# A change to a kernel

A Trainium2 kernel in Tile for eight cores. Each change is traced through the code before it is run; then its result is given, and at the end why.

## The inputs

From the reference program:

~~~python
D_MODEL = 1024
BATCH = 1
SEQ = 512
DEPTH = 1
HEAD_DIM = 64
ATTN_HEADS = 8
DILATION_GROUPS = ((128, 1), (512, 4), (2048, 16))
N_GROUPS = len(DILATION_GROUPS)
ATTN_WIDTH = ATTN_HEADS * HEAD_DIM
QKV_WIDTH = N_GROUPS * ATTN_WIDTH
BLOCK = 128
ROPE_THETA = 10000.0
NEG_INF = -1e30
SSM_GROUP = 16
SSM_GROUPS = 32
SSM_WIDTH = SSM_GROUP * SSM_GROUPS
SSM_STATE = 64
DT_MIN = 1e-3
DT_MAX = 1e-1
N_BRANCH = 2
IN_WIDTH = 3 * QKV_WIDTH + SSM_WIDTH + N_BRANCH * D_MODEL
D_FF = -(-(8 * D_MODEL) // (3 * 256)) * 256
DN_ALPHA = (2.0 * DEPTH) ** 0.25
DN_BETA = (8.0 * DEPTH) ** -0.25
LN_EPS = 1e-5
kernel_name = "dilated_attn_s5_gated_hybrid_deepnorm"
~~~

The reference program's inputs, by name, type and shape, before any split over the cores:

~~~text
x: bfloat16 [1, 512, 1024]
w_in: bfloat16 [1, 1024, 7168]
b_gate: bfloat16 [1, 2, 1024]
w_attn_br: bfloat16 [1, 512, 1024]
w_ssm_br: bfloat16 [1, 512, 1024]
w_out: bfloat16 [1, 1024, 1024]
ssm_a_re: bfloat16 [1, 32, 64]
ssm_a_im: bfloat16 [1, 32, 64]
ssm_log_dt: bfloat16 [1, 32]
ssm_b_re: bfloat16 [1, 32, 64, 16]
ssm_b_im: bfloat16 [1, 32, 64, 16]
ssm_c_re: bfloat16 [1, 32, 16, 64]
ssm_c_im: bfloat16 [1, 32, 16, 64]
ssm_d: bfloat16 [1, 512]
w_glu: bfloat16 [1, 512, 1024]
ln1_g: bfloat16 [1, 1024]
ln1_b: bfloat16 [1, 1024]
w_ff_gate: bfloat16 [1, 1024, 2816]
w_ff_up: bfloat16 [1, 1024, 2816]
w_ff_down: bfloat16 [1, 2816, 1024]
ln2_g: bfloat16 [1, 1024]
ln2_b: bfloat16 [1, 1024]
~~~

## The kernel

This version passes the check below.

~~~python
import math
import ml_dtypes
import numpy as np
import concourse.bass as bass
from concourse import mybir
from concourse.libnrt import PhysicalAddress, get_dma_mask_from_physical, logical_to_physical_core_id
BF = mybir.dt.bfloat16
F32 = mybir.dt.float32
ALU = mybir.AluOpType
ACT = mybir.ActivationFunctionType
AX = mybir.AxisListType
ALL8 = ("core_a", "core_b", "hbm")
GROUPS = [list(range(8))]
ALPHA = 2.0 ** 0.25
EPS = 1e-5
BIG = 1e30
def input_shard_spec():
    return {
        "ssm_a_re": (None, ALL8, None),
        "ssm_a_im": (None, ALL8, None),
        "ssm_log_dt": (None, ALL8),
        "ssm_b_re": (None, ALL8, None, None),
        "ssm_b_im": (None, ALL8, None, None),
        "ssm_c_re": (None, ALL8, None, None),
        "ssm_c_im": (None, ALL8, None, None),
        "ssm_d": (None, ALL8),
        "b_gate": (None, "core_a", ("core_b", "hbm")),
        "w_ff_gate": (None, None, ALL8),
        "w_ff_up": (None, None, ALL8),
        "w_ff_down": (None, ALL8, None),
    }
ORDERED = {mybir.EngineType.PE, mybir.EngineType.SP, mybir.EngineType.Pool, mybir.EngineType.Activation, mybir.EngineType.DVE}
def _constants():
    eye = np.eye(128, dtype=np.float32)
    rot = np.zeros((128, 128), np.float32)
    for m in range(128):
        b, d = divmod(m, 64)
        if d < 32:
            rot[b * 64 + d + 32, m] = -1.0
        else:
            rot[b * 64 + d - 32, m] = 1.0
    n = np.arange(128)
    causal = n[None, :] <= n[:, None]
    m1 = np.where(causal, 0.0, BIG)
    m2 = np.where(causal & (n[None, :] % 4 == n[:, None] % 4), 0.0, BIG)
    jm = np.zeros((128, 128), np.float32)
    for p in range(64):
        jm[64 + p, p] = 1.0
        jm[p, 64 + p] = -1.0
    f = 10000.0 ** (-np.arange(32, dtype=np.float32) / 32)
    tok = (4 * n[None, :] + np.arange(4)[:, None]).reshape(512).astype(np.float32)
    ang = tok[None, :] * f[np.arange(128) % 32][:, None]
    ones = np.full((128, 128), 1.0 / 1024, np.float32)
    half = (np.arange(128) >= 64).astype(np.float32)[:, None]
    small = np.zeros((128, 138), np.float32)
    small[:, 0:128] = np.arange(1, 129)
    small[:, 128:137] = [0, 1, 2, 3, 4, 3, 2, 1, 0]
    small[:, 137:138] = 2 * half - 1
    c16 = np.concatenate(
        [eye, small, -0.125 * eye, -0.125 * rot, rot, np.cos(ang), np.sin(ang), m1, m2, jm, ones], axis=1
    ).astype(ml_dtypes.bfloat16)
    pair = (1.0 / 1024) * (n[:, None] % 64 == n[None, :] % 64).astype(np.float32)
    return c16, pair
def kernel(tc, ins, outs):
    nc = tc.nc
    E = mybir.EngineType
    c16_np, pair_np = _constants()
    c16_d = nc.inline_tensor(c16_np, name="c16")
    pair_d = nc.inline_tensor(pair_np, name="pair")
    with tc.sbuf_pool(name="sb", bufs=1) as P:
        with tc.manual_schedule(engines=ORDERED):
            _body(tc, ins, outs, P, c16_d, pair_d, c16_np.shape[1])
def _body(tc, ins, outs, P, c16_d, pair_d, NC16):
    nc = tc.nc
    PS_ = tc.psum_pool(name="ps", bufs=1)
    PS = PS_.__enter__()
    out = outs[0]
    v, sc, gp, pe, sp = nc.vector, nc.scalar, nc.gpsimd, nc.tensor, nc.sync
    def bank(shape, dt=F32):
        return PS.tile(shape, dt, tag="b", bufs=4, name="bk")
    def wide(shape, dt=F32):
        return PS.tile(shape, dt, tag="s", bufs=2, name="wd")
    f = lambda shape, name, dt=F32: P.tile(shape, dt, name=name)
    c16 = f([128, NC16], "c16s", BF)
    x = ins["x"][0].rearrange("(n r) d -> r n d", r=4)
    xn = P.tile([128, 4, 1024], BF, name="xn", tag="A")
    sp.dma_start(out=c16[:, 0:266], in_=c16_d[:, 0:266])
    ident = c16[:, 0:128]
    idx, idx9, nsgn = c16[:, 128:256], c16[:, 256:265], c16[:, 265:266]
    C0 = 266
    iq, rq, rk = c16[:, C0 : C0 + 128], c16[:, C0 + 128 : C0 + 256], c16[:, C0 + 256 : C0 + 384]
    cosT, sinT = c16[:, C0 + 384 : C0 + 896], c16[:, C0 + 896 : C0 + 1408]
    m12 = c16[:, C0 + 1408 : C0 + 1664]
    jm, ones = c16[:, C0 + 1664 : C0 + 1792], c16[:, C0 + 1792 : C0 + 1920]
    ldt = f([128, 4], "ldt", BF)
    par = f([128, 2, 4], "par", BF)
    for t in range(4):
        sp.dma_start(out=xn[:, t, :], in_=x[t])
    pid = sp.partition_id()
    gp.dma_start(out=ldt[:], in_=ins["ssm_log_dt"][0:1, :].broadcast_to([128, 4]))
    for i, nm in enumerate(("ssm_a_re", "ssm_a_im")):
        for h in range(2):
            gp.dma_start(out=par[h * 64 : h * 64 + 64, i, :], in_=ins[nm][0].rearrange("g p -> p g"))
    msk = P.tile([128, 4, 768], BF, name="msk", tag="F")
    msk4 = msk[:, :, 0:512].rearrange("p r (s n) -> p r s n", s=4)
    gp.memset(msk[:, :, 0:512], 0.0)
    rows = f([18, 128], "rows", BF)
    bst = f([128, 2, 4, 16], "bst", BF)
    cn = f([64, 2, 2, 64], "cn", BF)
    dvb = f([64, 4], "dvb", BF)
    pidg = gp.partition_id()
    w_in = ins["w_in"][0].rearrange("(k p) f -> p k f", p=128)
    win = P.tile([128, 8, 896], BF, name="win", tag="win")
    wu, wv, wg = win[:, :, 576:640], win[:, :, 384:576], win[:, :, 640:896]
    col = lambda base, g: bass.ds(pid * 64 + base + g * 512, 64)
    def winc(lo, base, g):
        sp.dma_start(out=win[:, :, lo : lo + 64], in_=w_in[:, :, col(base, g)])
    def bload(h, i):
        hs = slice(h * 64, h * 64 + 64)
        nm = ("ssm_b_re", "ssm_b_im")[h ^ i]
        sp.dma_start(out=bst[hs, i], in_=ins[nm][0].rearrange("g p h -> p g h"))
    def cload(i):
        nm = ("ssm_c_re", "ssm_c_im")[i]
        sp.dma_start(out=cn[:, i], in_=ins[nm][0].rearrange("g h p -> (g h) p").unsqueeze(1).broadcast_to([64, 2, 64]))
    def dload(s_):
        sp.dma_start(out=dvb[s_ * 16 : s_ * 16 + 16], in_=ins["ssm_d"][0].rearrange("(g h) -> h g", h=16))
    sp.dma_start(out=wu, in_=w_in[:, :, bass.ds(pid * 64 + 4608, 64)])
    winc(0, 0, 0)
    winc(64, 0, 1)
    for i in range(2):
        for h in range(2):
            bload(h, i)
    winc(128, 1536, 0)
    winc(192, 1536, 1)
    cload(0)
    sp.dma_start(out=c16[:, 266:NC16], in_=c16_d[:, 266:NC16])
    cload(1)
    winc(256, 0, 2)
    sp.dma_start(out=rows[0:8], in_=ins["ln1_g"][0].rearrange("(k p) -> k p", p=128))
    winc(320, 1536, 2)
    sp.dma_start(out=rows[8:16], in_=ins["ln1_b"][0].rearrange("(k p) -> k p", p=128))
    winc(384, 3072, 0)
    sp.dma_start(out=rows[16:18], in_=ins["b_gate"][0, 0].rearrange("(j p) -> j p", p=128))
    winc(448, 3072, 1)
    dload(0)
    dload(1)
    winc(512, 3072, 2)
    dload(2)
    dload(3)
    sp.dma_start(out=wg, in_=w_in[:, :, bass.ds(pid * 256 + 5120, 256)])
    wag = f([128, 8, 1024], "wag", BF)
    sp.dma_start(out=wag[0:64], in_=ins["w_attn_br"][0].rearrange("(R c) f -> c R f", c=64))
    sp.dma_start(out=wag[64:128], in_=ins["w_glu"][0].rearrange("(R c) f -> c R f", c=64))
    wss = f([128, 4, 1024], "wss", BF)
    sp.dma_start(out=wss[:], in_=ins["w_ssm_br"][0].rearrange("(k p) f -> p k f", p=128))
    wo = f([128, 8, 1024], "wo", BF)
    wod = ins["w_out"][0].rearrange("(k p) f -> p k f", p=128)
    for i in range(2):
        sp.dma_start(out=wo[:, i * 4 : i * 4 + 4], in_=wod[:, i * 4 : i * 4 + 4])
    wdd = ins["w_ff_down"][0]
    gb2 = f([128, 2, 512], "gb2", BF)
    pair = f([128, 128], "pair")
    caz = f([128, 4, 128], "caz", BF)
    bz = f([128, 4, 176], "bz", BF)
    zr = f([128, 2, 4, 128], "zr", BF)
    wz = f([128, 512], "wz", BF)
    v.memset(wz[:], 0.0)
    ps_w = bank([128, 512])
    for _ in range(7):
        pe.matmul(ps_w[:], wz[:, 0:128], wz[:], start=True, stop=True)
    v.memset(zr[:, :, :, 0:1], 0.0)
    v.memset(caz[:, :, 0:48], 0.0)
    v.memset(bz[:], 0.0)
    yr = f([128, 8, 64], "yr", BF)
    ar = f([64, 8, 64], "ar", BF)
    gr = f([128, 8, 2, 64], "gr", BF)
    ha = f([128, 4, 8, 2, 64], "ha", BF)
    sg = f([128, 8, 64], "sg")
    PIECES = ((0, 1), (2,), (3,))
    pr = [f([128, 8, len(ms), 2, 64], "pr%d" % i, BF) for i, ms in enumerate(PIECES)]
    oall = f([128, 2, 8, 256], "oall", BF)
    v.memset(oall[:], 0.0)
    dsts = [yr[64:128], ar[:], gr[:], ha[:], sg[:], *[p[:] for p in pr], oall[:]]
    with tc.collective(replica_groups=GROUPS, shared_outs=dsts, sems=14) as cc:
        sems = iter(cc.sems)
        def exchange(dst, src, pattern):
            kind = "repeat" if "S" not in pattern.split("->")[0] else "rearrange"
            s = next(sems)
            cc.remote_dma_broadcast_einops(dst, src, remote_sem=s, **{kind: pattern})
            cc.wait_inc(s, 16, acquire=[dst])
        A2A = "R p S f -> S p R f"
        flat = lambda t: t.rearrange("p a b -> p (a b)")
        xT = f([128, 8, 512], "xT", BF)
        def xt(t):
            pst = bank([128, 8, 128], BF)
            for k in range(8):
                pe.transpose(pst[:, k, :], xn[:, t, k * 128 : (k + 1) * 128], ident)
            dst = xT[:, :, t * 128 : (t + 1) * 128]
            if t % 2 == 0:
                v.tensor_copy(dst, pst[:])
            else:
                sc.copy(dst, pst[:])
        MAGIC = 12582912.0
        def frac_(dst, src, tmp, e=v):
            e.tensor_scalar(tmp, src, MAGIC, -MAGIC, ALU.add, ALU.add)
            e.tensor_tensor(dst, src, tmp, ALU.subtract)
        b4 = lambda ap, n: ap.unsqueeze(2).broadcast_to([128, 4, n])
        i4 = idx.unsqueeze(1).broadcast_to([128, 4, 128])
        i9 = idx9.unsqueeze(1).broadcast_to([128, 4, 9])
        TWO_PI = 6.2831845
        dt_ = f([128, 4], "dt_")
        sc.activation(dt_[:], ldt[:], ACT.Exp)
        xt(0)
        xt(1)
        xt(2)
        xt(3)
        tr = f([128, 2, 4], "tr")
        v.tensor_tensor(tr[:], par[:], dt_[:].unsqueeze(1).broadcast_to([128, 2, 4]), ALU.mult)
        mag = f([128, 4, 9], "mag")
        v.tensor_tensor(mag[:], b4(tr[:, 0, :], 9), i9, ALU.mult)
        sc.activation(mag[:], mag[:], ACT.Exp)
        tn = f([128, 4], "tn")
        tn2 = f([128, 4], "tn2")
        v.tensor_scalar(tn[:], tr[:, 1, :], 1.0 / (2 * math.pi), None, ALU.mult)
        frac_(tn[:], tn[:], tn2[:])
        t4 = f([128, 4], "t4")
        tn4 = f([128, 4], "tn4")
        gp.tensor_scalar(t4[:], tn[:], 4.0, None, ALU.mult)
        frac_(t4[:], t4[:], tn4[:], gp)
        cang = P.tile([128, 2, 4, 128], F32, name="cang", tag="cang")
        cangt = P.tile([128, 2, 4, 128], F32, name="cangt", tag="cangt")
        gp.tensor_tensor(cang[:, 1], b4(t4[:], 128), i4, ALU.mult)
        gp.tensor_scalar(cang[:, 0], cang[:, 1], 0.25, None, ALU.add)
        frac_(cang[:], cang[:], cangt[:], gp)
        gp.affine_select(out=msk4, in_=msk4, pattern=[[1, 4], [-1, 4], [-4, 128]], compare_op=ALU.is_ge, fill=BIG, base=0, channel_multiplier=4)
        gp.affine_select(out=msk4, in_=msk4, pattern=[[-1, 4], [1, 4], [4, 128]], compare_op=ALU.is_ge, fill=BIG, base=128, channel_multiplier=-4)
        ang = f([128, 2, 4, 9], "ang")
        angt = f([128, 2, 4, 9], "angt")
        v.tensor_tensor(ang[:, 1], b4(tn[:], 9), i9, ALU.mult)
        v.tensor_scalar(ang[:, 0], ang[:, 1], 0.25, None, ALU.add)
        frac_(ang[:], ang[:], angt[:])
        cs = f([128, 2, 4, 9], "cs")
        sc.activation(cs[:], ang[:], ACT.Sin, scale=TWO_PI)
        xm = f([128, 8, 64], "xm", BF)
        gp.tensor_copy(
            xm[:].rearrange("p k (r n) -> p (k r) n", r=4),
            xT[:].rearrange("p k (r n) -> p (k r) n", r=4)[:, :, bass.ds(pidg * 16, 16)],
        )
        blk = lambda r: slice(r * 128, r * 128 + 128)
        qa = f([128, 512], "qa", BF)
        kb = f([128, 512], "kb", BF)
        qk2 = f([128, 2, 512], "qk2", BF)
        rt = P.tile([128, 3, 3, 512], BF, name="rt", tag="B")
        def qk_mm(i):
            psq = bank([128, 512])
            for k in range(8):
                pe.matmul(psq[:], win[:, k, i * 128 : i * 128 + 128], xT[:, k, :], start=(k == 0), stop=(k == 7))
            sc.copy(rt[:, i, 0, :], psq[:])
        def qk_rot(i):
            v.tensor_tensor(rt[:, i, 1, :], rt[:, i, 0, :], cosT, ALU.mult)
            v.tensor_tensor(rt[:, i, 2, :], rt[:, i, 0, :], sinT, ALU.mult)
        rps = {}
        def rope(i):
            if i < 2:
                ps2 = rps[i] = bank([128, 512])
                pe.matmul(ps2[:], iq if i == 0 else ident, rt[:, i, 1, :], start=True, stop=False)
                pe.matmul(ps2[:], rq if i == 0 else rk, rt[:, i, 2, :], start=False, stop=True)
                if i:
                    sc.copy(kb[:], ps2[:])
            else:
                for j, (a, b) in enumerate(((iq[:, 0:64], rq[:, 0:64]), (ident[:, 64:128], rk[:, 64:128]))):
                    ps2 = bank([128, 512])
                    pe.matmul(ps2[64:128], a, rt[:, i, 1, :], start=True, stop=False)
                    pe.matmul(ps2[64:128], b, rt[:, i, 2, :], start=False, stop=True)
                    sc.copy(qk2[64:128, j, :], ps2[64:128])
        ps_u = bank([128, 4, 64])
        for r in range(4):
            for k in range(8):
                pe.matmul(ps_u[:, r, :], xT[:, k, blk(r)], wu[:, k, :], start=(k == 0), stop=(k == 7))
        ub = f([128, 4, 4, 16], "ub", BF)
        v.tensor_copy(ub[:], ps_u[:].rearrange("p r (g h) -> p g r h", h=16))
        qk_mm(0)
        mcs = f([128, 2, 4, 9], "mcs")
        v.tensor_tensor(mcs[:], cs[:], mag[:].unsqueeze(1).broadcast_to([128, 2, 4, 9]), ALU.mult)
        am1 = f([128, 4], "am1")
        v.tensor_scalar(am1[:], mcs[:, 0, :, 1], -1.0, None, ALU.add)
        y1 = mcs[:, 1, :, 1]
        lre, lim = par[:, 0, :], par[:, 1, :]
        q = f([128, 6, 4], "q")
        v.tensor_tensor(q[:, 0, :], lre, lre, ALU.mult)
        v.tensor_tensor(q[:, 1, :], lim, lim, ALU.mult)
        v.tensor_tensor(q[:, 0, :], q[:, 0, :], q[:, 1, :], ALU.add)
        v.reciprocal(q[:, 0, :], q[:, 0, :])
        v.tensor_tensor(q[:, 1, :], am1[:], lre, ALU.mult)
        v.tensor_tensor(q[:, 2, :], y1, lim, ALU.mult)
        v.tensor_tensor(q[:, 1, :], q[:, 1, :], q[:, 2, :], ALU.add)
        v.tensor_tensor(q[:, 3, :], y1, lre, ALU.mult)
        v.tensor_tensor(q[:, 4, :], am1[:], lim, ALU.mult)
        v.tensor_tensor(q[:, 3, :], q[:, 3, :], q[:, 4, :], ALU.subtract)
        fre, fim = f([128, 4], "fre"), f([128, 4], "fim")
        v.tensor_tensor(fre[:], q[:, 1, :], q[:, 0, :], ALU.mult)
        v.tensor_tensor(fim[:], q[:, 3, :], q[:, 0, :], ALU.mult)
        nsf = f([128, 1], "nsf")
        v.tensor_copy(nsf[:], nsgn)
        bs = f([128, 4, 16], "bs")
        v.tensor_scalar(bs[:], bst[:, 1], nsf[:], None, ALU.mult)
        b1 = bst[:, 0]
        fb = lambda ap: ap.unsqueeze(2).broadcast_to([128, 4, 16])
        bb = f([128, 2, 4, 16], "bb")
        bt = f([128, 2, 4, 16], "bt")
        v.tensor_tensor(bb[:, 0], fb(fre[:]), b1, ALU.mult)
        v.tensor_tensor(bt[:, 0], fb(fim[:]), bs[:], ALU.mult)
        v.tensor_tensor(bb[:, 1], fb(fre[:]), bs[:], ALU.mult)
        v.tensor_tensor(bt[:, 1], fb(fim[:]), b1, ALU.mult)
        v.tensor_tensor(bb[:, 0], bb[:, 0], bt[:, 0], ALU.add)
        v.tensor_tensor(bb[:, 1], bb[:, 1], bt[:, 1], ALU.subtract)
        ps_ut = bank([64, 4, 128], BF)
        for g in range(4):
            pe.transpose(ps_ut[:, g, :], ub[:, g].rearrange("p s h -> p (s h)"), ident)
        uT = f([64, 4, 128], "uT", BF)
        sc.copy(uT[:], ps_ut[:])
        r8 = P.tile([128, 4, 128], F32, name="r8", tag="r8")
        sc.copy(r8[:], mag[:, :, 4:5].broadcast_to([128, 4, 128]))
        v.memset(r8[:, :, 0:1], 0.0)
        sc.copy(msk[:, :, 512:768], m12.unsqueeze(1).broadcast_to([128, 4, 256]))
        qk_rot(0)
        qk_mm(1)
        ps_c = bank([128, 2, 64], BF)
        for vv in range(2):
            pe.transpose(ps_c[:, vv, :], cn[:, vv].rearrange("c s p -> c (s p)"), ident[0:64, 0:64])
        cmat = f([128, 2, 4, 16], "cmat")
        sc.copy(cmat[:].rearrange("p v g h -> p v (g h)"), ps_c[:])
        qk_mm(2)
        e1 = f([128, 4, 4, 16], "e1")
        e2 = f([128, 4, 4, 16], "e2")
        eT = f([128, 4, 4, 16], "eT", BF)
        jb = lambda ap: ap.unsqueeze(3).broadcast_to([128, 4, 4, 16])
        hb = lambda ap: ap.unsqueeze(2).broadcast_to([128, 4, 4, 16])
        v.tensor_tensor(e1[:], jb(mcs[:, 0, :, 5:9]), hb(bb[:, 0]), ALU.mult)
        v.tensor_tensor(e2[:], jb(mcs[:, 1, :, 5:9]), hb(bb[:, 1]), ALU.mult)
        v.tensor_tensor(eT[:], e1[:], e2[:], ALU.add)
        rope(0)
        ps_e = bank([64, 4, 128], BF)
        for g in range(4):
            pe.transpose(ps_e[:, g, :], eT[:, g].rearrange("p s h -> p (s h)"), ident)
        em = f([64, 4, 128], "em", BF)
        sc.copy(em[:], ps_e[:])
        ctab = f([128, 2, 4, 128], "ctab", BF)
        sc.activation(ctab[:], cang[:], ACT.Sin, scale=TWO_PI)
        sc.copy(qa[:], rps[0][:])
        qk_rot(1)
        va = f([128, 4, 192], "va", BF)
        def v_mm(t):
            ps_v = bank([128, 2, 192])
            for i in range(2):
                for k in range(8):
                    pe.matmul(ps_v[:, i, :], xT[:, k, blk(2 * t + i)], wv[:, k, :], start=(k == 0), stop=(k == 7))
            return lambda: sc.copy(va[:, 2 * t : 2 * t + 2], ps_v[:])
        t12 = f([128, 2, 4, 5], "t12")
        v.tensor_copy(t12[0:64, 0], mcs[0:64, 0, :, 0:5])
        v.tensor_scalar(t12[64:128, 0], mcs[64:128, 1, :, 0:5], -1.0, None, ALU.mult)
        v.tensor_scalar(t12[0:64, 1], mcs[0:64, 1, :, 0:5], -1.0, None, ALU.mult)
        v.tensor_scalar(t12[64:128, 1], mcs[64:128, 0, :, 0:5], -1.0, None, ALU.mult)
        jb5 = lambda ap: ap.unsqueeze(3).broadcast_to([128, 4, 5, 16])
        hb5 = lambda ap: ap.unsqueeze(2).broadcast_to([128, 4, 5, 16])
        oa = f([128, 4, 5, 16], "oa")
        ob = f([128, 4, 5, 16], "ob")
        oa2 = f([128, 4, 5, 16], "oa2")
        ob2 = f([128, 4, 5, 16], "ob2")
        o2 = f([128, 4, 5, 16], "o2", BF)
        gp.tensor_tensor(oa2[:], jb5(t12[:, 1]), hb5(cmat[:, 0]), ALU.mult)
        gp.tensor_tensor(ob2[:], jb5(t12[:, 0]), hb5(cmat[:, 1]), ALU.mult)
        gp.tensor_tensor(o2[:], oa2[:], ob2[:], ALU.subtract)
        v.tensor_copy(bz[:, :, 48:64], bb[:, 0])
        v.tensor_tensor(oa[:], jb5(t12[:, 0]), hb5(cmat[:, 0]), ALU.mult)
        v.tensor_tensor(ob[:], jb5(t12[:, 1]), hb5(cmat[:, 1]), ALU.mult)
        v.tensor_tensor(caz[:, :, 48:128].rearrange("p g (j h) -> p g j h", h=16), oa[:], ob[:], ALU.add)
        dvi = f([64, 4, 64], "dvi")
        v.tensor_tensor(
            dvi[:], ident[0:64, 0:64].unsqueeze(1).broadcast_to([64, 4, 64]), dvb[:].unsqueeze(2).broadcast_to([64, 4, 64]), ALU.mult
        )
        rope(1)
        ps_x = bank([128, 4, 128])
        for g in range(4):
            pe.matmul(ps_x[:, g, :], em[:, g, :], uT[:, g, :], start=True, stop=True)
        qk_rot(2)
        v_mm(0)()
        zz = f([128, 2, 4, 128], "zz", BF)
        v.tensor_tensor(zz[:, 0], ps_x[:], ctab[:, 0], ALU.mult)
        v.tensor_tensor(zz[:, 1], ps_x[:], ctab[:, 1], ALU.mult)
        ps_z = bank([128, 512])
        pe.matmul(ps_z[:], ident, zz[:, 0].rearrange("p g c -> p (g c)"), start=True, stop=False)
        pe.matmul(ps_z[:], jm, zz[:, 1].rearrange("p g c -> p (g c)"), start=False, stop=True)
        ps_p = bank([128, 18], BF)
        pe.transpose(ps_p[:], rows[:], ident[0:18, 0:18])
        prm = f([128, 18], "prm")
        sc.copy(prm[:], ps_p[:])
        lnf = prm[:, 0:16].rearrange("p (w k) -> p w k", w=2)
        bgp = prm[:, 16:18]
        lna = f([128, 2, 8], "lna")
        sc.mul(lna[:], lnf, ALPHA)
        lnb16 = f([128, 8], "lnb16", BF)
        sc.copy(lnb16[:], prm[:, 8:16])
        zs = f([128, 4, 128], "zs")
        v.tensor_tensor_scan(zs[:].rearrange("p g c -> p (g c)"), r8[:].rearrange("p g c -> p (g c)"), ps_z[:], 0.0, ALU.mult, ALU.add)
        v.tensor_tensor(zr[:, 0, :, 1:128], zs[:, :, 0:127], ctab[:, 0, :, 0:127], ALU.mult)
        v.tensor_tensor(zr[:, 1, :, 1:128], zs[:, :, 0:127], ctab[:, 1, :, 0:127], ALU.mult)
        rope(2)
        ps_d = bank([128, 4, 64])
        for g in range(4):
            for s_ in range(4):
                a = 48 - 16 * s_
                pe.matmul(ps_d[:, g, :], bz[:, g, a : a + 128], caz[:, g, a : a + 64], start=(s_ == 0), stop=(s_ == 3))
        dm = f([64, 4, 64], "dm", BF)
        v.tensor_tensor(dm[:], ps_d[0:64], dvi[:], ALU.add)
        pb = P.tile([128, 4, 768], BF, name="pb", tag="pb")
        ptb = P.tile([128, 4, 6, 128], BF, name="ptb", tag="ptb")
        st = f([128, 4, 3], "st")
        at = P.tile([64, 8, 64], BF, name="at", tag="wfa")
        wides = {}
        def scores(r):
            s_ = wides[r] = wide([128, 1024])
            pe.matmul(s_[:, 0:512], qa[0:64, blk(r)], kb[0:64, :], start=True, stop=True)
            pe.matmul(s_[:, 512:640], qa[64:128, blk(r)], kb[64:128, blk(r)], start=True, stop=True)
            pe.matmul(s_[:, 640:768], qk2[64:128, 0, blk(r)], qk2[64:128, 1, blk(r)], start=True, stop=True)
            v.tensor_tensor_reduce(s_[:, 0:768], s_[:, 0:768], msk[:, r, :], 1.0, 3e38, ALU.add, ALU.min, accum_out=st[:, r, 0:1])
            sc.activation(pb[:, r, :], s_[:, 0:768], ACT.Exp, bias=st[:, r, 0:1], scale=-1.0, accum_out=st[:, r, 1:2])
        def norm(r):
            v.reciprocal(st[:, r, 2:3], st[:, r, 1:2])
            v.tensor_scalar(pb[:, r, :], pb[:, r, :], st[:, r, 2:3], None, ALU.mult)
        def ptr(r):
            pst = bank([128, 6, 128], BF)
            for j in range(6):
                pe.transpose(pst[:, j, :], pb[:, r, j * 128 : (j + 1) * 128], ident)
            if r % 2:
                v.tensor_copy(ptb[:, r], pst[:])
            else:
                sc.copy(ptb[:, r], pst[:])
        def pv(r, ps_o):
            for j in range(6):
                lhs = va[:, j, 0:64] if j < 4 else va[:, r, (j - 3) * 64 : (j - 2) * 64]
                pe.matmul(ps_o[r // 2][:, r % 2, :], lhs, ptb[:, r, j, :], start=(j == 0), stop=(j == 5))
        def at_copy(h, ps_o):
            (v.tensor_copy if h else sc.copy)(
                at[:].rearrange("p S (r n) -> p r S n", r=4)[:, 2 * h : 2 * h + 2],
                ps_o[h][:].rearrange("p r (S n) -> p r S n", S=8),
            )
        bgh = f([128, 2], "bgh")
        gt = f([128, 2, 512], "gt", BF)
        gs = P.tile([128, 8, 2, 64], BF, name="gs", tag="wfb")
        def gate_mm(j):
            psg = bank([128, 512])
            for k in range(8):
                pe.matmul(psg[:], wg[:, k, j * 128 : (j + 1) * 128], xT[:, k, :], start=(k == 0), stop=(k == 7))
            return lambda: sc.activation(gt[:, j, :], psg[:], ACT.Tanh, bias=bgh[:, j : j + 1], scale=0.5)
        def gate_out(j):
            v.tensor_scalar(
                gs[:, :, j, :].rearrange("p S (r n) -> p r S n", r=4),
                gt[:, j, :].rearrange("p (r S n) -> p r S n", r=4, S=8), 0.5, 0.5, ALU.mult, ALU.add,
            )
        v.tensor_scalar(bgh[:], bgp, 0.5, None, ALU.mult)
        scores(0)
        scores(1)
        va_copy = v_mm(1)
        ps_y = bank([128, 4, 4, 16])
        for g in range(4):
            pe.matmul(ps_y[:, :, g, :], uT[:, g, :], dm[:, g, :], start=True, stop=False)
            pe.matmul(ps_y[:, :, g, :], zr[:, 0, g, :], caz[:, g, 64:128], start=False, stop=False)
            pe.matmul(ps_y[:, :, g, :], zr[:, 1, g, :], o2[:, g, 1:5, :].rearrange("p j h -> p (j h)"), start=False, stop=True)
        yf = ps_y[:].rearrange("n t g h -> n (t g h)")
        gq = f([128, 256], "gq")
        gy = f([128, 4, 4, 16], "gy", BF)
        sc.activation(gq[:], yf, ACT.Square, scale=math.sqrt(0.044715))
        va_copy()
        norm(0)
        norm(1)
        v.scalar_tensor_tensor(gq[:], gq[:], 1.0, yf, ALU.add, ALU.mult)
        sc.activation(gq[:], gq[:], ACT.Tanh, scale=math.sqrt(2.0 / math.pi))
        scores(2)
        scores(3)
        v.scalar_tensor_tensor(gy[:].rearrange("n t g h -> n (t g h)"), gq[:], 1.0, yf, ALU.add, ALU.mult)
        gate_act = gate_mm(0)
        norm(2)
        ptr(0)
        norm(3)
        ptr(1)
        ptr(2)
        gate_act()
        ps_gt = bank([64, 4, 128], BF)
        ptr(3)
        wsum = f([128, 8], "wsum")
        wjk = P.tile([128, 1024], BF, name="wjk", tag="cang")
        def row_mean(ks):
            for k in ks:
                v.tensor_scalar(wjk[:], wo[:, k, :], 1.0 / 1024, 0.0, ALU.mult, ALU.add, accum_out=wsum[:, k : k + 1])
        wgg = P.tile([128, 8, 352], BF, name="wgg", tag="A")
        nj = (128, 128, 96)
        fbias = f([128, 3, 2], "fbias")
        def gain(eng, i, ks):
            for k in ks:
                o_, g_ = (wgu if i else wgg)[:, k, :], lnf[:, 0, k : k + 1]
                if eng is sc:
                    sc.activation(o_, wf(i, k), ACT.Identity, scale=g_)
                else:
                    v.tensor_scalar(o_, wf(i, k), g_, None, ALU.mult)
        def fold(i, psb, ks=range(8)):
            for j in range(3):
                n = nj[j]
                for k in ks:
                    pe.matmul(
                        psb[0:n, j, i : i + 1], wf(i, k)[:, j * 128 : j * 128 + n], lnb16[:, k : k + 1],
                        start=(i == 0 and j == 0 and k == 0), stop=(k == 7), skip_group_check=True,
                    )
        def fold_out(i, psb):
            sc.copy(fbias[:, 0:2, i : i + 1], psb[:, 0:2, i : i + 1])
            sc.copy(fbias[0:96, 2, i : i + 1], psb[0:96, 2, i : i + 1])
        wjk2 = P.tile([128, 1024], BF, name="wjk2", tag="cangt")
        def row_mean2(ks):
            for k in ks:
                sc.activation(wjk2[:], wo[:, k, :], ACT.Copy, scale=1.0 / 1024, accum_out=wsum[:, k : k + 1])
        ps_o = [bank([64, 2, 128]) for _ in range(2)]
        pv(0, ps_o)
        pv(1, ps_o)
        at_copy(0, ps_o)
        for t in range(4):
            pe.transpose(ps_gt[:, t, :], gy[:, t].rearrange("n g h -> n (g h)"), ident)
        ys_ = f([64, 8, 4, 16], "ys_", BF)
        v.tensor_copy(ys_[:].rearrange("p S t n -> p t S n"), ps_gt[:].rearrange("p t (S n) -> p t S n", S=8))
        exchange(yr[64:128], ys_[:].rearrange("p S t n -> p S (t n)"), A2A)
        pv(2, ps_o)
        pv(3, ps_o)
        at_copy(1, ps_o)
        exchange(ar[:], at[:], A2A)
        wfg_d = ins["w_ff_gate"][0].rearrange("(k p) f -> p k f", p=128)
        wfa = P.tile([128, 4, 352], BF, name="wfa", tag="wfa")
        sp.dma_start(out=wfa[:], in_=wfg_d[:, 0:4])
        gate_out(0)
        xa = f([128, 8, 64], "xa", BF)
        v.tensor_scalar(xa[:], xm[:], ALPHA, None, ALU.mult)
        row_mean2((0, 1))
        row_mean((2, 3, 4))
        gate_mm(1)()
        gate_out(1)
        exchange(gr[:].rearrange("p R j f -> p R (j f)"), gs[:].rearrange("p S j f -> p S (j f)"), A2A)
        wfb = P.tile([128, 12, 352], BF, name="wfb", tag="wfb")
        sp.dma_start(out=wfb[:, 0:4], in_=wfg_d[:, 4:8])
        sp.dma_start(out=wfb[:, 4:12], in_=ins["w_ff_up"][0].rearrange("(k p) f -> p k f", p=128))
        wf = lambda i, k: wfb[:, 4 + k] if i else (wfa[:, k] if k < 4 else wfb[:, k - 4])
        row_mean((5, 7))
        row_mean2((6,))
        ps_t = wide([128, 64])
        psb = wide([128, 3, 2])
        for k in range(8):
            pe.matmul(ps_t[:], ones, xa[:, k], start=(k == 0), stop=False)
        ps_g = [bank([128, 4, 64]) for _ in range(2)]
        ps_a = bank([128, 8, 64])
        for i, m in enumerate((4, 5, 6, 7, 0, 1, 2, 3)):
            for R in range(8):
                pe.matmul(ps_g[m // 4][:, m % 4, :], wag[64:128, R, m * 128 : (m + 1) * 128], yr[64:128, R, :], start=(R == 0), stop=(R == 7))
                pe.matmul(ps_a[:, i, :], wag[0:64, R, i * 128 : (i + 1) * 128], ar[:, R, :], start=(R == 0), stop=(R == 7))
        fold(0, psb, range(4))
        th = f([128, 4, 64], "th", BF)
        sc.activation(th[:], ps_g[1][:], ACT.Tanh, scale=0.25)
        wob = P.tile([128, 8, 128], BF, name="wob", tag="ptb")
        sc.copy(wob[:], wsum[:].unsqueeze(2).broadcast_to([128, 8, 128]))
        gain(sc, 0, range(0, 4))
        wgu = P.tile([128, 8, 352], BF, name="wgu", tag="win")
        t1 = f([128, 2, 256], "t1", BF)
        def attn_gate(h):
            v.tensor_tensor(t1[:, h], gr[:, 2 * h : 2 * h + 2].rearrange("p R j f -> p (R j f)"), flat(ps_a[:, h * 4 : h * 4 + 4]), ALU.mult)
        ysx = f([128, 4, 64], "ysx", BF)
        v.scalar_tensor_tensor(ysx[:], th[:], 1.0, ps_g[0][:], ALU.add, ALU.mult)
        attn_gate(0)
        attn_gate(1)
        dmy = f([128, 2], "dmy")
        v.memset(dmy[:], 1.0)
        epsb = f([128, 1], "epsb")
        v.memset(epsb[:], EPS)
        sc.activation(dmy[:, 0:1], dmy[:, 1:2], ACT.Sqrt)
        def warm(n):
            ps_w = bank([128, 512])
            for _ in range(n):
                pe.matmul(ps_w[:], ident, xT[:, 0, :], start=True, stop=True)
        t2 = f([128, 2, 256], "t2", BF)
        mx = f([128, 8, 64], "mx", BF)
        for h in range(2):
            ps_s = bank([128, 4, 64])
            for m in range(4):
                for k in range(4):
                    c0 = (h * 4 + m) * 128
                    pe.matmul(ps_s[:, m, :], wss[:, k, c0 : c0 + 128], ysx[:, k, :], start=(k == 0), stop=(k == 3))
            v.scalar_tensor_tensor(t2[:, h], flat(ps_s[:]), 0.25, gr[:, 4 + 2 * h : 6 + 2 * h].rearrange("p R j f -> p (R j f)"), ALU.mult, ALU.mult)
            v.tensor_tensor(flat(mx[:, h * 4 : h * 4 + 4]), t1[:, h], t2[:, h], ALU.add)
        ps_m = [bank([128, 4, 64]) for _ in range(2)]
        xc = P.tile([128, 8, 64], F32, name="xc", tag="r8")
        dd = f([128, 8, 64], "dd", BF)
        GA = "R p f -> S p R f"
        halves = (slice(0, 4), slice(4, 8))
        for mh in range(2):
            for kh in range(2):
                if mh == 0 and kh == 1:
                    for k in range(8):
                        pe.matmul(ps_t[:], wob[:, k], mx[:, k], start=False, stop=(k == 7))
                for m in range(4):
                    for k in range(kh * 4, kh * 4 + 4):
                        c0 = (mh * 4 + m) * 128
                        pe.matmul(
                            ps_m[mh][:, m, :], wo[:, k, c0 : c0 + 128], mx[:, k, :],
                            start=(k == 0 and m == 0), stop=(k == 7), skip_group_check=True,
                        )
        sq = f([128, 8, 64], "sq", BF)
        GA = "R p f -> S p R f"
        for h, hs in enumerate(halves):
            v.scalar_tensor_tensor(xc[:, hs], xm[:, hs], ALPHA, ps_t[:].unsqueeze(1).broadcast_to([128, 4, 64]), ALU.mult, ALU.subtract)
            v.tensor_tensor(dd[:, hs], xc[:, hs], ps_m[h][:], ALU.add)
            for qd in (2 * h, 2 * h + 1):
                exchange(ha[:, qd].rearrange("p R k f -> p R (k f)"), flat(dd[:, 2 * qd : 2 * qd + 2]), GA)
            sc.activation(sq[:, hs], dd[:, hs], ACT.Square)
        gain(v, 1, range(0, 4))
        fold(0, psb, range(4, 8))
        fold_out(0, psb)
        ps_t2 = bank([128, 64])
        for k in range(8):
            pe.matmul(ps_t2[:], ones, sq[:, k], start=(k == 0), stop=(k == 7))
        vv = f([128, 64], "vv")
        v.tensor_scalar(vv[:], ps_t2[:], EPS, None, ALU.add)
        v.reciprocal(vv[:], vv[:])
        for kk in (4, 6):
            for i in range(2):
                gain(v, i, (kk, kk + 1))
        fold(1, psb)
        fold_out(1, psb)
        warm(1)
        rs = f([128, 64], "rs")
        sc.activation(rs[:], vv[:], ACT.Sqrt)
        sc.activation(dmy[:, 0:1], dmy[:, 1:2], ACT.Silu)
        exchange(sg[:], rs[:], GA)
        wd = P.tile([128, 3, 1024], BF, name="wd", tag="pb")
        for j in range(3):
            n = 128 if j < 2 else 96
            gp.dma_start(out=wd[0:n, j], in_=wdd[j * 128 : j * 128 + n])
        gp.dma_start(out=pair[:], in_=pair_d[:, :])
        for i, nm in enumerate(("ln2_g", "ln2_b")):
            for h in range(2):
                gp.dma_start(out=gb2[h * 64 : h * 64 + 64, i], in_=ins[nm][0:1, h * 512 : h * 512 + 512].broadcast_to([64, 512]))
        hT = f([128, 4, 2, 64], "hT", BF)
        v.tensor_tensor(dd[:], dd[:], rs[:].unsqueeze(1).broadcast_to([128, 8, 64]), ALU.mult)
        for k in range(8):
            v.tensor_scalar(
                hT[:, k % 4, k // 4].rearrange("p (n r) -> p r n", r=4), dd[:, k].rearrange("p (r n) -> p r n", r=4),
                lna[:, 0, k : k + 1], lna[:, 1, k : k + 1], ALU.mult, ALU.add,
            )
        ac = P.tile([128, 3, 512], BF, name="ac", tag="F")
        tgs = P.tile([128, 2, 512], F32, name="tgs", tag="cangt")
        tus = P.tile([128, 2, 2, 512], BF, name="tus", tag="B")
        rsa = sg[:].rearrange("p R f -> p (R f)")
        PS_.__exit__(None, None, None)
        PS2 = tc.psum_pool(name="ps2", bufs=1)
        PS = PS2.__enter__()
        def bank(shape, dt=F32):
            return PS.tile(shape, dt, tag="c", bufs=8, name="bk")
        pgu = [[bank([128, 512]) for _ in range(2)] for _ in range(3)]
        def act_a(j):
            n = nj[j]
            v.tensor_tensor(tgs[0:n, j % 2], pgu[j][0][0:n], rsa[0:n], ALU.mult)
            sc.activation(tus[0:n, j % 2, 1], tgs[0:n, j % 2], ACT.Silu, bias=fbias[0:n, j, 0:1])
        def act_b(j):
            n = nj[j]
            v.tensor_tensor(tus[0:n, j % 2, 0], pgu[j][1][0:n], rsa[0:n], ALU.mult)
            v.scalar_tensor_tensor(ac[0:n, j], tus[0:n, j % 2, 0], fbias[0:n, j, 1:2], tus[0:n, j % 2, 1], ALU.add, ALU.mult)
        for j in range(3):
            n = nj[j]
            ws = list(enumerate((wgg, wgu)))
            order = [(i, w, k) for i, w in ws for k in range(8)]
            if j == 0:
                order.sort(key=lambda t: t[2] // 2)
            for i, w, k in order:
                pe.matmul(
                    pgu[j][i][0:n], w[:, k, j * 128 : j * 128 + n], ha[:, k // 2, :, k % 2, :],
                    start=(k == 0), stop=(k == 7),
                )
                if k == 7:
                    (act_b if i else act_a)(j)
        sc.activation(dmy[:, 0:1], dmy[:, 1:2], ACT.Sqrt)
        tiles = {}
        pdall = P.tile([128, 4096], BF, name="pdall", tag="A")
        pds = [
            pdall[:, ms[0] * 1024 : (ms[-1] + 1) * 1024].rearrange("p (S m h f) -> p S m h f", S=8, h=2, f=64) for ms in PIECES
        ]
        def down(p, js):
            for mi, m4 in enumerate(PIECES[p]):
                for h in range(2):
                    if (m4, h) not in tiles:
                        tiles[m4, h] = bank([128, 512])
                    dst = tiles[m4, h]
                    for j in js:
                        c0 = (h * 4 + m4) * 128
                        pe.matmul(dst[:], wd[0 : nj[j], j, c0 : c0 + 128], ac[0 : nj[j], j], start=(j == 0), stop=(j == 2))
                    if j == 2:
                        o_ = pds[p][:, :, mi, h, :].rearrange("p S (n r) -> p S n r", r=4)
                        i_ = dst[:].rearrange("p (S r n) -> p S n r", S=8, r=4)
                        (sc.copy if h else v.tensor_copy)(o_, i_)
            if j == 2:
                exchange(pr[p][:].rearrange("p R m h f -> p R (m h f)"), pds[p].rearrange("p S m h f -> p S (m h f)"), A2A)
        r2 = P.tile([128, 512], F32, name="r2", tag="r8")
        sums = f([128, 3, 2], "sums")
        junk = f([128, 256], "junk", BF)
        ps_q = bank([128, 2])
        def gather(p):
            ms = PIECES[p]
            ps_f = bank([128, len(ms), 128])
            for mi, m4 in enumerate(ms):
                pe.matmul(ps_f[:, mi, :], hT[:, m4].rearrange("p h t -> p (h t)"), ident, start=True, stop=False)
                for R in range(8):
                    pe.matmul(ps_f[:, mi, :], pr[p][:, R, mi].rearrange("p h f -> p (h f)"), ident, start=False, stop=(R == 7))
            cs_ = slice(ms[0] * 128, (ms[-1] + 1) * 128)
            v.tensor_scalar(r2[:, cs_], flat(ps_f[:]), 1.0, 0.0, ALU.mult, ALU.add, accum_out=sums[:, p, 0:1])
            sc.activation(junk[:, 0 : len(ms) * 128], flat(ps_f[:]), ACT.Square, accum_out=sums[:, p, 1:2])
        down(0, (0, 1))
        down(0, (2,))
        down(1, (0, 1, 2))
        down(2, (0, 1, 2))
        gather(0)
        warm(4)
        gather(1)
        gather(2)
        for i in range(3):
            pe.matmul(ps_q[:], pair[:], sums[:, i], start=(i == 0), stop=(i == 2))
        sm = f([128, 4], "sm")
        v.tensor_scalar(sm[:, 2:3], ps_q[:, 0:1], ps_q[:, 0:1], None, ALU.mult)
        v.tensor_scalar(sm[:, 2:3], ps_q[:, 1:2], sm[:, 2:3], 0.0, ALU.subtract, ALU.max)
        sc.activation(sm[:, 3:4], sm[:, 2:3], ACT.Sqrt, bias=epsb[:])
        on = f([128, 512], "on", BF)
        rg = P.tile([128, 512], F32, name="rg", tag="cangt")
        for c in range(2):
            cs_ = slice(c * 256, c * 256 + 256)
            v.scalar_tensor_tensor(rg[:, cs_], r2[:, cs_], ps_q[:, 0:1], gb2[:, 0, cs_], ALU.subtract, ALU.mult)
            if c == 0:
                v.reciprocal(sm[:, 3:4], sm[:, 3:4])
            v.scalar_tensor_tensor(on[:, cs_], rg[:, cs_], sm[:, 3:4], gb2[:, 1, cs_], ALU.mult, ALU.add)
        so = [next(sems) for _ in range(2)]
        for arm in tc.SwitchCoreId([mybir.EngineType.Pool], n=256):
            base, rank = arm.logical - arm.logical % 8, arm.logical % 8
            phys = [logical_to_physical_core_id(base + r, arm.node_id_4 & 1, trn_type="TRN2") for r in range(8)]
            masks = [get_dma_mask_from_physical(p, phys[0]) for p in phys]
            pa = PhysicalAddress.from_phys(phys[0])
            for c in range(2):
                if rank:
                    cc.remote_dma(
                        oall[:, c, rank], on[:, c * 256 : c * 256 + 256], remote_sem=so[c],
                        pid=pa.pnc, routing_id=pa.rid, dma_engine_mask=masks[rank],
                    )
                else:
                    cc.wait_inc(so[c], sum(bin(m).count("1") for m in masks[1:]), acquire=[oall[:, c]])
    for h in range(2):
        gp.dma_start(out=out[0, 0:64, h * 512 : h * 512 + 512], in_=on[h * 64 : h * 64 + 64])
    outv = out[0].rearrange("(R t) d -> t R d", t=64)
    for c in range(2):
        for h in range(2):
            d0 = h * 512 + c * 256
            (sp if h else sc).dma_start(out=outv[:, 1:8, d0 : d0 + 256], in_=oall[h * 64 : h * 64 + 64, c, 1:8])
    PS2.__exit__(None, None, None)
~~~

## The check

Each version is built for the chip and then run in the instruction-level simulator with its race detector on. The run must end, and the outputs must be finite and agree with the reference within bounds. A version can fail by a data race, a semaphore race, a deadlock, NaN or inf, wrong values, a read of memory that it has not written, or a refusal by the build. The simulator fills memory that was never written with NaN and refuses most reads of bytes that still belong to an earlier tile. Tile gives a tile its slot at its first write; tiles of one tag take their slots in the order in which the code first writes them, while other ready work may be reordered; a deadlock over slots is found when the kernel is built.

## Change 1, to the kernel above

~~~diff
--- before.py
+++ after.py
@@ -375,7 +375,7 @@
         v.tensor_tensor(oa[:], jb5(t12[:, 0]), hb5(cmat[:, 0]), ALU.mult)
         v.tensor_tensor(ob[:], jb5(t12[:, 1]), hb5(cmat[:, 1]), ALU.mult)
         v.tensor_tensor(caz[:, :, 48:128].rearrange("p g (j h) -> p g j h", h=16), oa[:], ob[:], ALU.add)
-        dvi = f([64, 4, 64], "dvi")
+        dvi = f([64, 4, 64], "dvi", BF)
         v.tensor_tensor(
             dvi[:], ident[0:64, 0:64].unsqueeze(1).broadcast_to([64, 4, 64]), dvb[:].unsqueeze(2).broadcast_to([64, 4, 64]), ALU.mult
         )
@@ -410,9 +410,13 @@
         for g in range(4):
             for s_ in range(4):
                 a = 48 - 16 * s_
-                pe.matmul(ps_d[:, g, :], bz[:, g, a : a + 128], caz[:, g, a : a + 64], start=(s_ == 0), stop=(s_ == 3))
+                pe.matmul(ps_d[:, g, :], bz[:, g, a : a + 128], caz[:, g, a : a + 64], start=(s_ == 0), stop=(s_ == 3), skip_group_check=True)
         dm = f([64, 4, 64], "dm", BF)
-        v.tensor_tensor(dm[:], ps_d[0:64], dvi[:], ALU.add)
+        pe.matmul(
+            ps_d[0:64].rearrange("p g f -> p (g f)"), ident[0:64, 0:64], dvi[:].rearrange("p g f -> p (g f)"),
+            start=False, stop=True, skip_group_check=True,
+        )
+        sc.copy(dm[:], ps_d[0:64])
         pb = P.tile([128, 4, 768], BF, name="pb", tag="pb")
         ptb = P.tile([128, 4, 6, 128], BF, name="ptb", tag="ptb")
         st = f([128, 4, 3], "st")
@@ -476,6 +480,8 @@
         norm(1)
         v.scalar_tensor_tensor(gq[:], gq[:], 1.0, yf, ALU.add, ALU.mult)
         sc.activation(gq[:], gq[:], ACT.Tanh, scale=math.sqrt(2.0 / math.pi))
+        xa = f([128, 8, 64], "xa", BF)
+        sc.mul(xa[:], xm[:], ALPHA)
         scores(2)
         scores(3)
         v.scalar_tensor_tensor(gy[:].rearrange("n t g h -> n (t g h)"), gq[:], 1.0, yf, ALU.add, ALU.mult)
@@ -484,6 +490,9 @@
         ptr(0)
         norm(3)
         ptr(1)
+        ps_t = wide([128, 64])
+        for k in range(8):
+            pe.matmul(ps_t[:], ones, xa[:, k], start=(k == 0), stop=False)
         ptr(2)
         gate_act()
         ps_gt = bank([64, 4, 128], BF)
@@ -535,9 +544,6 @@
         wfa = P.tile([128, 4, 352], BF, name="wfa", tag="wfa")
         sp.dma_start(out=wfa[:], in_=wfg_d[:, 0:4])
         gate_out(0)
-        xa = f([128, 8, 64], "xa", BF)
-        v.tensor_scalar(xa[:], xm[:], ALPHA, None, ALU.mult)
-        row_mean2((0, 1))
         row_mean((2, 3, 4))
         gate_mm(1)()
         gate_out(1)
@@ -548,10 +554,7 @@
         wf = lambda i, k: wfb[:, 4 + k] if i else (wfa[:, k] if k < 4 else wfb[:, k - 4])
         row_mean((5, 7))
         row_mean2((6,))
-        ps_t = wide([128, 64])
         psb = wide([128, 3, 2])
-        for k in range(8):
-            pe.matmul(ps_t[:], ones, xa[:, k], start=(k == 0), stop=False)
         ps_g = [bank([128, 4, 64]) for _ in range(2)]
         ps_a = bank([128, 8, 64])
         for i, m in enumerate((4, 5, 6, 7, 0, 1, 2, 3)):
@@ -714,7 +717,10 @@
                 for R in range(8):
                     pe.matmul(ps_f[:, mi, :], pr[p][:, R, mi].rearrange("p h f -> p (h f)"), ident, start=False, stop=(R == 7))
             cs_ = slice(ms[0] * 128, (ms[-1] + 1) * 128)
-            v.tensor_scalar(r2[:, cs_], flat(ps_f[:]), 1.0, 0.0, ALU.mult, ALU.add, accum_out=sums[:, p, 0:1])
+            if p < 2:
+                v.tensor_scalar(r2[:, cs_], flat(ps_f[:]), 1.0, 0.0, ALU.mult, ALU.add, accum_out=sums[:, p, 0:1])
+            else:
+                sc.activation(r2[:, cs_], flat(ps_f[:]), ACT.Identity, accum_out=sums[:, p, 0:1])
             sc.activation(junk[:, 0 : len(ms) * 128], flat(ps_f[:]), ACT.Square, accum_out=sums[:, p, 1:2])
         down(0, (0, 1))
         down(0, (2,))
~~~

### Trace

1. The diff, hunk by hunk.
- Hunk 1: `dvi` becomes BF, [64, 4, 64].
- Hunk 2: the `ps_d` matmuls take `skip_group_check=True`. A new matmul `ident[0:64, 0:64]` × `dvi` with `start=False` goes into `ps_d[0:64]`, and `dm` becomes a ScalarE copy instead of a VectorE add.
- Hunk 3: `xa` and its scaling move ahead of `scores(2)`, from VectorE to ScalarE.
- Hunk 4: `ps_t = wide([128, 64])` and its eight matmuls move between `ptr(1)` and `ptr(2)`; pool tag "s", bufs=2.
- Hunk 5: the old `xa` lines and `row_mean2((0, 1))` are deleted.
- Hunk 6: the old `ps_t` lines are deleted; `psb` stays.
- Hunk 7: in `gather`, p=2 forms `r2` and `sums[:, 2, 0:1]` by a ScalarE Identity.

2. Hunk 1 and the operands of the new matmul. `dvi` is written by the VectorE multiply of `ident` and `dvb`, before `rope(1)`, under the same name. As BF it is a legal moving operand: K=64 partitions starting at 0, N = 4·64 = 256 columns, 1 KiB of fp32 output, inside one 2 KiB bank. The stationary operand is 64×64 bf16, so the output has 64 partitions, 0 to 63. Shapes agree. Rounding D to bf16 is no loss in the data, since `dvb` is already BF and the factors are 0 or 1.

3. Does the new matmul add to what `ps_d` holds? The four groups run in order:
- g=0: `start=(s_ == 0)` at s_=0, so the written bits of the whole bank are cleared over all four quadrants (M=128), then columns 0–63 are set; s_=1..3 accumulate there.
- g=1: s_=0 has start again. The Trainium skill's PSUM page states that such a matmul clears bits over the whole 2 KiB bank on the quadrants written, not only its own columns. Columns 0–63 lose their bits and keep their data; columns 64–127 get theirs.
- g=2: columns 0–127 now clear, 128–191 set.
- g=3: columns 0–191 clear, 192–255 set.
The new matmul has `start=False` over columns 0–255. Where the bit is set it adds (192–255); where it is clear it overwrites (0–191). So `dm[:, 0:3]` becomes `dvi` alone, and the sum over `bz`·`caz` survives only for g=3. The old code read `ps_d` by VectorE and was insensitive to the bits. This is a finding: three of the four SSM groups lose their within-block direct term, which gives finite wrong numbers in `ps_y`. Nothing stops the run there, since `skip_group_check=True` silences the group check.

4. `sc.copy(dm[:], ps_d[0:64])` reads PSUM partitions 0–63 and writes bf16 to SBUF, legal for ScalarE. It sits after the `rope(2)` copies on the ACT queue and waits only on the PE matmul, whose input `dvi` is earlier on VectorE. No cycle appears.

5. Hunk 3. `sc.mul(xa[:], xm[:], ALPHA)` reads `xm`, written by GpSimd's `tensor_copy` right after `xT`. `xa` has its own name and slot. ACT neighbours are the Tanh on `gq` and the Exp of `scores(2)`; neither feeds `xm`. Closed.

6. Hunk 4, slots of tag "s". Order of first writes: scores(0) slot 0, scores(1) slot 1, scores(2) slot 0, scores(3) slot 1, `ps_t` slot 0, `psb` slot 1. `ps_t` needs the Exp of `scores(2)` finished; that instruction precedes on ACT and depends on PE and VectorE work before `ptr(0)`. PE then waits at `ps_t` for `xa` and this Exp only. `psb` later takes the slot that the Exp of `scores(3)` frees. The order of the two tiles is unchanged, so no deadlock arises. The open `ps_t` group resumes with `start=False` for `wob`; does another start hit its bank between? `psb` and the "b" tiles live in other banks, so its bits survive. Closed.

7. Hunk 5: who still writes `wsum`? `wsum = f([128, 8], "wsum")` has no memset. The remaining calls are `row_mean((2, 3, 4))`, `row_mean((5, 7))` and `row_mean2((6,))`. They write columns 2, 3, 4, 5, 7 and 6 by `accum_out=wsum[:, k : k + 1]`. Columns 0 and 1 came only from `row_mean2((0, 1))`, which is removed; no added line of the diff writes them. Then `sc.copy(wob[:], wsum[:].unsqueeze(2).broadcast_to([128, 8, 128]))` reads all eight columns. Bytes 0–7 of each partition of `wsum` are never written: the fill is NaN. If that read were let through, `wob[:, 0]` and `wob[:, 1]` would become NaN and enter `ps_t` in the matmul loop `wob[:, k], mx[:, k]`, then `xc`, `dd`, and everything after. The unwritten read is certain on every schedule.

8. The other effects of that deletion: `wjk2` (tag "cangt") is now first written by `row_mean2((6,))`, after `ctab` has been formed from `cang`, so the `cangt` slot is free. No wait is lost.

9. Hunk 7. For p=2, `ps_f` is [128, 1, 128]; `cs_` = 384 to 512; the Identity writes `r2[:, 384:512]` in fp32 and accumulates into `sums[:, 2, 0:1]`. The later reads of `r2` by VectorE and of `sums` by PE see written bytes; both PSUM readers of `ps_f` are on one engine, so no bank conflict arises between them.

10. Weighing. Two faults are certain. The bits of `ps_d` corrupt values silently and are seen only at the comparison of outputs. The read of `wsum[:, 0:2]` touches never-written memory during the run, before any output is compared, and its NaN would also mask the wrong values. The forecast is a failure by an unwritten read at the `wob` copy; should the check name the consequence instead, it would be NaN.

Verdict before the run: it reads memory that it has not written, or goes out of bounds (chance of passing: 2 in 100).

### Result

The version read memory that it had not written, or went out of bounds.

~~~text
concourse.bass_interp.WorkerFailure: Worker process crashed during simulation: 1 (exit code 1), 2 (exit code 1), 3 (exit code 1), 4 (exit code 1), 5 (exit code 1), 6 (exit code 1), 7 (exit code 1), 8 (exit code 1)
Worker 1 raised RuntimeError: Attempt to read data for sbuf tensor wsum_636 (id: 94) accessed memory that's partially uninitialized
(The other workers' errors are in this exception's `raised`, and on stderr.)
~~~

## Trying a fix

Step 7 names this fault: the message's `wsum_636` (id 94), partially uninitialized, is `wsum`, whose columns 0 and 1 lost their writer, read at `wob`. The repair restores `row_mean2((0, 1))`. Step 3's finding on `ps_d` needs one `start` per bank, so it is mended too.

~~~diff
--- before.py
+++ after.py
@@ -411,5 +411,8 @@
             for s_ in range(4):
                 a = 48 - 16 * s_
-                pe.matmul(ps_d[:, g, :], bz[:, g, a : a + 128], caz[:, g, a : a + 64], start=(s_ == 0), stop=(s_ == 3), skip_group_check=True)
+                pe.matmul(
+                    ps_d[:, g, :], bz[:, g, a : a + 128], caz[:, g, a : a + 64],
+                    start=(g == 0 and s_ == 0), stop=(s_ == 3), skip_group_check=True,
+                )
         dm = f([64, 4, 64], "dm", BF)
         pe.matmul(
@@ -545,4 +548,5 @@
         sp.dma_start(out=wfa[:], in_=wfg_d[:, 0:4])
         gate_out(0)
+        row_mean2((0, 1))
         row_mean((2, 3, 4))
         gate_mm(1)()
~~~

All eight columns of `wsum` are written again before `wob` reads them. In `ps_d` only g=0, s_=0 clears the bits; each later group overwrites its clear columns, then adds, and the `dvi` matmul finds all 256 columns set. No tile or semaphore is added. The remaining risk is a hidden fault in the moved `ps_t` group or the ScalarE accumulation in `gather`; both look sound, so a pass is likely. Chance of passing: 90 in 100.

The patched version passed the check.

The run confirms that `wsum` has all its writers again; the patched version was not run on a chip. The patch cures the fault and gives up only the deletion of `row_mean2((0, 1))`. One `start` per bank is not the only cure for step 3's finding on `ps_d`: each group's share of `dvi` could instead be added inside the `g` loop, before the next `start`.

## Why change 1 failed

The deciding rule is the check's: every byte read by a copy such as the one into `wob` must have a writer. `wsum` has no memset, so before the change the call `row_mean2((0, 1))`, ahead of the copy into `wob` in ACT order, was all that protected columns 0 and 1.

A chip would be harmed too, though not run: `wob[:, 0]` and `wob[:, 1]` would carry whatever lay in that SBUF into the mean held in `ps_t`, which `xc` subtracts.

The trace in hindsight. Step 7 decided it, and its columns 0 and 1 are right.

Step 3's "finite wrong numbers in `ps_y`", counted as certain in step 10, is not borne out by a run: the failing run stopped before any output was compared, and the patched version has one `start` for the bank. On the chip the PSUM page's whole-bank clearing still points to an overwrite of columns 0–191; that was not run.

The pass also supports steps 5, 6 and 9.

To carry over. When a change moves or deletes a block, list every call in it and check that each column of a shared accumulator such as `wsum` still has a writer before the whole tile is read.
